# A change to a kernel

A Trainium2 kernel in Tile for eight cores. Each change is traced through the code before it is run; then its result is given, and at the end why.

## The reference

~~~python
import jax, jax.numpy as jnp
from jax import lax
import numpy as np
D_MODEL = 2048
BATCH = 1
SEQ = 256
DEPTH = 1
GDN_HEADS = 16
GDN_HEAD_K = 128
GDN_HEAD_V = 128
GDN_CONV = 4
GDN_CHUNK = 64
QK_W = GDN_HEADS * GDN_HEAD_K
V_W = GDN_HEADS * GDN_HEAD_V
SC_WIDTH = 2048
SC_CONV = 3
D_FF = -(-8 * D_MODEL // (3 * 256)) * 256
EPS = 1e-6
IN_SIZES = (QK_W, QK_W, V_W, V_W, GDN_HEADS, GDN_HEADS, SC_WIDTH, SC_WIDTH, SC_WIDTH, D_MODEL, D_MODEL)
IN_WIDTH = sum(IN_SIZES)
kernel_name = "hybrid_gdn_shortconv_gated_merge"
def rms_norm(x, g):
    xf = x.astype(jnp.float32)
    y = xf * lax.rsqrt(jnp.mean(xf * xf, axis=-1, keepdims=True) + EPS)
    return (y * g.astype(jnp.float32)).astype(x.dtype)
def l2_norm(x):
    return x * lax.rsqrt(jnp.sum(x * x, axis=-1, keepdims=True) + EPS)
def partition(t, sizes):
    out, start = [], 0
    for s in sizes:
        out.append(t[..., start:start + s])
        start += s
    return out
def causal_dwconv(x, w):
    K = w.shape[0]
    T = x.shape[1]
    xp = jnp.pad(x, ((0, 0), (K - 1, 0), (0, 0)))
    y = xp[:, 0:T] * w[0]
    for i in range(1, K):
        y = y + xp[:, i:i + T] * w[i]
    return y
def gated_delta_chunked(q, k, v, g, beta):
    Bn, T, H, Dk = q.shape
    Dv = v.shape[-1]
    C = GDN_CHUNK
    N = T // C
    def to_chunks(t):
        t = jnp.moveaxis(t, 2, 1)
        return t.reshape(t.shape[:2] + (N, C) + t.shape[3:])
    q, k, v, g, beta = map(to_chunks, (q * (Dk ** -0.5), k, v, g, beta))
    g = jnp.cumsum(g, axis=-1)
    causal = jnp.tril(jnp.ones((C, C), dtype=bool))
    strict = jnp.tril(jnp.ones((C, C), dtype=bool), -1)
    decay = jnp.exp(jnp.where(causal, g[..., :, None] - g[..., None, :], -jnp.inf))
    k_beta = k * beta[..., None]
    a_low = jnp.where(strict, jnp.einsum('bhnid,bhnjd->bhnij', k_beta, k) * decay, 0.0)
    t_mat = a_low + jnp.eye(C, dtype=a_low.dtype)
    rhs = jnp.concatenate([v * beta[..., None], k_beta * jnp.exp(g)[..., None]], axis=-1)
    sol = lax.linalg.triangular_solve(t_mat, rhs, left_side=True, lower=True, unit_diagonal=True)
    u, w = sol[..., :Dv], sol[..., Dv:]
    attn_intra = jnp.einsum('bhnid,bhnjd->bhnij', q, k) * decay
    q_dec = q * jnp.exp(g)[..., None]
    g_last = g[..., -1]
    k_dec = k * jnp.exp(g_last[..., None] - g)[..., None]
    def step(S, xs):
        q_c, k_c, u_c, w_c, attn_c, gl_c = xs
        v_new = u_c - jnp.einsum('bhcd,bhdv->bhcv', w_c, S)
        o = jnp.einsum('bhcd,bhdv->bhcv', q_c, S) + jnp.einsum('bhij,bhjv->bhiv', attn_c, v_new)
        S = S * jnp.exp(gl_c)[..., None, None] + jnp.einsum('bhcd,bhcv->bhdv', k_c, v_new)
        return S, o
    xs = tuple(jnp.moveaxis(t, 2, 0) for t in (q_dec, k_dec, u, w, attn_intra, g_last))
    S0 = jnp.zeros((Bn, H, Dk, Dv), dtype=jnp.float32)
    _, o = lax.scan(step, S0, xs)
    o = jnp.moveaxis(o, 0, 2).reshape(Bn, H, T, Dv)
    return jnp.moveaxis(o, 1, 2)
def gdn_branch(q, k, v, z, b, a, conv_w, A_log, dt_bias, norm_g):
    Bn, T, _ = q.shape
    dtype = q.dtype
    qkv = jax.nn.silu(causal_dwconv(jnp.concatenate([q, k, v], axis=-1), conv_w))
    q, k, v = partition(qkv.astype(jnp.float32), (QK_W, QK_W, V_W))
    q = l2_norm(q.reshape(Bn, T, GDN_HEADS, GDN_HEAD_K))
    k = l2_norm(k.reshape(Bn, T, GDN_HEADS, GDN_HEAD_K))
    v = v.reshape(Bn, T, GDN_HEADS, GDN_HEAD_V)
    beta = jax.nn.sigmoid(b.astype(jnp.float32))
    g = -jnp.exp(A_log.astype(jnp.float32)) * jax.nn.softplus(a.astype(jnp.float32) + dt_bias.astype(jnp.float32))
    o = gated_delta_chunked(q, k, v, g, beta)
    o = rms_norm(o, norm_g) * jax.nn.silu(z.reshape(Bn, T, GDN_HEADS, GDN_HEAD_V).astype(jnp.float32))
    return o.reshape(Bn, T, V_W).astype(dtype)
def setup_float32(seed: int = 0) -> dict:
    key = jax.random.key(0)
    ks = jax.random.split(key, 17)
    L = DEPTH
    nrm = lambda k, shape, fan_in: jax.random.normal(k, shape, jnp.float32) * (fan_in ** -0.5)
    gain = lambda k, shape: 1.0 + 0.02 * jax.random.normal(k, shape, jnp.float32)
    return {
        "x": jax.random.normal(ks[0], (BATCH, SEQ, D_MODEL), jnp.float32),
        "ln_mix_g": gain(ks[1], (L, D_MODEL)),
        "w_in": nrm(ks[2], (L, D_MODEL, IN_WIDTH), D_MODEL),
        "conv_qkv_w": nrm(ks[3], (L, GDN_CONV, 2 * QK_W + V_W), GDN_CONV),
        "A_log": jnp.log(jax.random.uniform(ks[4], (L, GDN_HEADS), jnp.float32, 1.0, 16.0)),
        "dt_bias": 0.1 * jax.random.normal(ks[5], (L, GDN_HEADS), jnp.float32),
        "gdn_norm_g": gain(ks[6], (L, GDN_HEAD_V)),
        "w_proj_a": nrm(ks[7], (L, V_W, D_MODEL), V_W),
        "conv_sc_w": nrm(ks[8], (L, SC_CONV, SC_WIDTH), SC_CONV),
        "w_proj_b": nrm(ks[9], (L, SC_WIDTH, D_MODEL), SC_WIDTH),
        "w_out": nrm(ks[10], (L, D_MODEL, D_MODEL), D_MODEL),
        "ln_ffn_g": gain(ks[11], (L, D_MODEL)),
        "w_gate": nrm(ks[12], (L, D_MODEL, D_FF), D_MODEL),
        "w_up": nrm(ks[13], (L, D_MODEL, D_FF), D_MODEL),
        "w_down": nrm(ks[14], (L, D_FF, D_MODEL), D_FF),
        "ln_final_g": gain(ks[15], (D_MODEL,)),
    }
def reference_float32(x, ln_mix_g, w_in, conv_qkv_w, A_log, dt_bias, gdn_norm_g, w_proj_a, conv_sc_w,
              w_proj_b, w_out, ln_ffn_g, w_gate, w_up, w_down, ln_final_g):
    h = x
    for l in range(DEPTH):
        xn = rms_norm(h, ln_mix_g[l])
        proj = jnp.einsum('btd,de->bte', xn, w_in[l])
        q, k, v, z, b, a, sc_b, sc_c, sc_h, gate_a, gate_b = partition(proj, IN_SIZES)
        o_a = gdn_branch(q, k, v, z, b, a, conv_qkv_w[l], A_log[l], dt_bias[l], gdn_norm_g[l])
        o_b = sc_b * causal_dwconv(sc_c * sc_h, conv_sc_w[l])
        merged = (jax.nn.sigmoid(gate_a) * jnp.einsum('btv,vd->btd', o_a, w_proj_a[l])
                  + jax.nn.sigmoid(gate_b) * jnp.einsum('btc,cd->btd', o_b, w_proj_b[l]))
        h = h + jnp.einsum('btd,de->bte', merged, w_out[l])
        hn = rms_norm(h, ln_ffn_g[l])
        ff = jax.nn.silu(jnp.einsum('btd,df->btf', hn, w_gate[l])) * jnp.einsum('btd,df->btf', hn, w_up[l])
        h = h + jnp.einsum('btf,fd->btd', ff, w_down[l])
    return rms_norm(h, ln_final_g)
_drawn_inputs = setup_float32
def setup_float32(seed=0):
    import zlib
    import numpy as np
    out = dict(_drawn_inputs(seed))
    spreads = {}
    factors = {'dt_bias': 8.0, 'gdn_norm_g': 8.0, 'ln_ffn_g': 4.446, 'ln_final_g': 2.748}
    for name, (base, spread) in spreads.items():
        noise = np.random.default_rng([zlib.crc32(name.encode()), seed]).standard_normal(out[name].shape)
        drawn = base * np.exp(spread * noise) if base else spread * noise
        out[name] = __import__('jax').numpy.asarray(drawn.astype(out[name].dtype))
    for name, factor in factors.items():
        out[name] = (out[name] * factor).astype(out[name].dtype)
    return out
def setup_inputs():
    return {k: jnp.asarray(v).astype(jnp.bfloat16) for k, v in setup_float32(0).items()}
def reference(**inputs):
    out = reference_float32(**{k: v.astype(jnp.float32) for k, v in inputs.items()})
    return jax.tree.map(lambda v: v.astype(jnp.bfloat16), out)
~~~

## The kernel

This version passes the check below.

~~~python
import numpy as np
import ml_dtypes
import concourse.bass as bass
from concourse import mybir
AX = ("core_a", "core_b", "hbm")
BF = mybir.dt.bfloat16
F32 = mybir.dt.float32
AF = mybir.ActivationFunctionType
OP = mybir.AluOpType
AXX = mybir.AxisListType.X
D = 2048
KT = 16
EPS = 1e-6
GROUPS = [list(range(8))]
def input_shard_spec():
    col = (None, None, AX)
    return {
        "w_proj_a": col,
        "w_proj_b": col,
        "w_out": col,
        "w_gate": col,
        "w_up": col,
        "w_down": col,
        "conv_sc_w": col,
        "A_log": (None, AX),
        "dt_bias": (None, AX),
        "ln_ffn_g": (None, AX),
        "ln_final_g": (AX,),
    }
def _consts():
    i = np.arange(128)
    cols = []
    cols.append(np.eye(128))
    cols.append(np.ones((128, 128)))
    cols.append((i[:, None] <= i[None, :]) * 1.0)
    cols.append(np.where(i[:, None] <= i[None, :], 0.0, -1e30))
    low = lambda m: -1.0 * (
        (i[:, None] // (2 * m) == i[None, :] // (2 * m))
        & ((i[:, None] // m) % 2 == 1)
        & ((i[None, :] // m) % 2 == 0)
    )
    cols.append(low(1).T)
    for m in (2, 4, 8, 16, 32, 64):
        cols.append(low(m))
    return np.concatenate(cols, axis=1).astype(ml_dtypes.bfloat16)
def kernel(tc, ins, outs):
    nc = tc.nc
    out = outs[0]
    V, A, G, PE, SP = nc.vector, nc.scalar, nc.gpsimd, nc.tensor, nc.sync
    x = ins["x"][0]
    w_in = ins["w_in"][0]
    wa, wb, wo = ins["w_proj_a"][0], ins["w_proj_b"][0], ins["w_out"][0]
    wg, wu, wd = ins["w_gate"][0], ins["w_up"][0], ins["w_down"][0]
    cdram = nc.inline_tensor(_consts(), name="gdn_consts")
    import contextlib
    es = contextlib.ExitStack()
    with es, nc.allow_non_contiguous_dma(reason="small parameter loads"), nc.allow_low_precision(reason="bf16 operands"):
        per = es.enter_context(tc.sbuf_pool(name="per", bufs=1))
        wpool = es.enter_context(tc.sbuf_pool(name="w8", bufs=6))
        def P(shape, dt, name):
            return per.tile(shape, dt, name=name)
        wgu = P([128, KT, 1408], BF, "wgu")
        ex = [P([128, 8, 2, 128], BF, f"ex{i}") for i in range(6)]
        ob_all, oa_all, mg_all = ex[0:2], ex[2:4], ex[4:6]
        h_all = [P([128, 8, 256], BF, f"h_all{h}") for h in range(2)]
        s_all = [P([128, 8, 2], BF, f"s_all{h}") for h in range(4)]
        cst = P([128, 11, 128], BF, "cst")
        ident, ones, utri, negm, nm1T = (cst[:, k, :] for k in range(5))
        nmask = {m: cst[:, 5 + k, :] for k, m in enumerate((2, 4, 8, 16, 32, 64))}
        xT_own = P([128, 2, 256], BF, "xT_own")
        vec = P([128, 49], F32, "vec")
        gmix, cw, csc, ng, gffn = vec[:, 0:16], vec[:, 16:40], vec[:, 40:46], vec[:, 46:47], vec[:, 47:49]
        gfin = P([128, 256], BF, "gfin")
        hT = [P([128, 2, 128], F32, f"hT{h}") for h in range(2)]
        htok = [P([128, 256], F32, f"htok{h}") for h in range(2)]
        tga = P([128, 2, 256], F32, "tga")
        tgb = P([128, 2, 256], F32, "tgb")
        hpay = [P([128, 256], BF, f"hpay{h}") for h in range(2)]
        mpay = [P([128, 2, 128], BF, f"mpay{h}") for h in range(2)]
        rbc = [P([128, 128], F32, f"rbc{h}") for h in range(2)]
        mhalf = P([128, 4], F32, "mhalf")
        phalf = P([128, 2, 2], F32, "phalf")
        V.memset(mhalf[:], -0.5)
        V.memset(phalf[:], 0.5)
        stA = es.enter_context(contextlib.ExitStack())
        ccA = stA.enter_context(tc.collective(
            replica_groups=GROUPS,
            shared_outs=[t[:] for t in (*ex, *h_all, *s_all)],
            sems=20))
        semA = iter(ccA.sems)
        def rsqrt(dst, src, eps, scale=1.0):
            V.tensor_scalar(dst, src, scale, eps, OP.mult, OP.add)
            return G.tensor_tensor(dst, dst, mhalf[:, 0:dst.shape[1]], op=OP.pow)
        def dep(later, earlier, cls):
            tc.add_manual_dep(later.ins, earlier.ins.name,
                              mybir.DependencyInfo(cls, mybir.DependencyReason.DATA), reason="kernel order")
        def after(later, earlier):
            dep(later, earlier, mybir.DependencyClass.NoSync)
        stream = []
        def wdma(dst, src, ahead=5):
            i = SP.dma_start(out=dst, in_=src)
            if len(stream) >= ahead:
                dep(i, stream[-ahead], mybir.DependencyClass.Sync)
            stream.append(i)
            return i
        def hilo(dst, src):
            V.tensor_scalar(dst[:, 0:1], src, EPS / 8, None, OP.add)
            return V.scalar_tensor_tensor(dst[:, 1:2], src, EPS / 8, dst[:, 0:1], OP.add, OP.subtract)
        def rms(dst, src):
            V.reduce_sum(dst[:], src[:], axis=mybir.AxisListType.XY)
            G.tensor_tensor(dst[:], dst[:], mhalf[:, 0:1], op=OP.pow)
        def allgather(cc, sem, dst, src, pat):
            inc = cc.remote_dma_broadcast_einops(dst, src, remote_sem=sem, repeat=pat)
            cc.wait_inc(sem, inc, acquire=[dst])
        with contextlib.ExitStack() as early:
            ep = early.enter_context(tc.sbuf_pool(name="early", bufs=1))
            def E(shape, dt, name):
                return ep.tile(shape, dt, name=name)
            def T2(shape, name):
                return ep.tile(shape, F32, name=name, tag="f2", bufs=4)
            def T1(shape, name):
                return ep.tile(shape, BF, name=name, tag="b1", bufs=3)
            xt = wpool.tile([128, 2, D], BF, name="xt", tag="w8")
            xnT = E([128, KT, 256], BF, "xnT")
            wab = E([128, KT, 32], BF, "wab")
            warm = T1([128, 512], "warm")
            V.memset(warm[:], 0.0)
            def load_x(c):
                SP.dma_start(out=xt[:, :, c * 512:(c + 1) * 512],
                             in_=x[:, c * 512:(c + 1) * 512].rearrange("(a p) f -> p a f", p=128))
            load_x(0)
            load_x(1)
            vrowA = E([16, 128], BF, "vrowA")
            vrowB = E([9, 128], BF, "vrowB")
            cvr = E([4, 3, 256], BF, "cvr")
            alog = E([128, 2], BF, "alog")
            dtb = E([128, 2], BF, "dtb")
            cv3 = cdram[:, :].rearrange("p (k c) -> p k c", c=128)
            A.dma_start(out=cst[:, 0:2, :], in_=cv3[:, 0:2, :])
            A.dma_start(out=vrowA[:], in_=ins["ln_mix_g"][0].rearrange("(k p) -> k p", p=128))
            pid = nc.partition_id()
            G.dma_start(out=cvr[:], in_=ins["conv_qkv_w"][0].rearrange("t (s e) -> t s e", s=3)[:, :, bass.ds(pid * 256, 256)])
            G.dma_start(out=alog[:], in_=ins["A_log"][0].partition_broadcast(128))
            G.dma_start(out=dtb[:], in_=ins["dt_bias"][0].partition_broadcast(128))
            G.dma_start(out=vrowB[0:6, :], in_=ins["conv_sc_w"][0].rearrange("t (h c) -> (t h) c", h=2))
            G.dma_start(out=vrowB[6:7, :], in_=ins["gdn_norm_g"][:, :])
            G.dma_start(out=vrowB[7:9, :], in_=ins["ln_ffn_g"][0].rearrange("(h c) -> h c", h=2))
            G.dma_start(out=gfin[:], in_=ins["ln_final_g"][:].partition_broadcast(128))
            xo = E([128, 2, 256], BF, "xo")
            def load_sq(src, name):
                t = wpool.tile([128, KT, 256], BF, name=name, tag="w8")
                for qd in range(4):
                    wdma(t[:, qd * 4:(qd + 1) * 4, :], src[qd * 512:(qd + 1) * 512, :].rearrange("(k p) c -> p k c", p=128))
                return t
            def load_in(off, name):
                return load_sq(w_in[:, bass.ds(pid * 256 + off, 256)], name)
            w_k = wpool.tile([128, KT, 256], BF, name="w_k", tag="w8")
            for qd in range(4):
                wdma(w_k[:, qd * 4:(qd + 1) * 4, :], w_in[qd * 512:(qd + 1) * 512, bass.ds(pid * 256 + 2048, 256)].rearrange("(k p) c -> p k c", p=128))
                if qd < 2:
                    load_x(qd + 2)
            wdma(wab[:], w_in[:, 8192:8224].rearrange("(k p) c -> p k c", p=128))
            w_v = load_in(4096, "w_v")
            wdma(cst[:, 2:, :], cv3[:, 2:, :])
            w_q = load_in(0, "w_q")
            w_z = load_in(6144, "w_z")
            wdma(xo[:], x[:, bass.ds(pid * 256, 256)].rearrange("(a p) f -> p a f", p=128))
            w_ga = load_in(14368, "w_ga")
            w_c = load_in(8224 + 2048, "w_c")
            w_h = load_in(8224 + 4096, "w_h")
            w_b = load_in(8224, "w_b")
            w_gb = load_in(14368 + 2048, "w_gb")
            w_pa = load_sq(wa, "w_pa")
            w_pb = load_sq(wb, "w_pb")
            w_o = load_sq(wo, "w_o")
            GOFF = (0, 512, 1024)
            for blk, wdt in ((0, 256), (1, 256), (2, 192)):
                for gu, src in ((0, wg), (1, wu)):
                    o = GOFF[blk] + gu * wdt
                    for qd in range(4):
                        wdma(wgu[:, qd * 4:(qd + 1) * 4, o:o + wdt],
                             src[qd * 512:(qd + 1) * 512, blk * 256:blk * 256 + wdt].rearrange("(k p) c -> p k c", p=128),
                             2)
            ps1 = early.enter_context(tc.psum_pool(name="psA", bufs=1))
            def proj_ps(name):
                return ps1.tile([128, 2, 256], F32, name=name, tag="proj", bufs=3)
            def big_ps(name, shape=(128, 4, 128), dt=F32):
                return ps1.tile(list(shape), dt, name=name, tag="big", bufs=3)
            def inv_ps(name, a, shape):
                return ps1.tile(list(shape), F32, name=name, tag=f"inv{a}", bufs=1)
            tsl = lambda a: slice(a * 128, (a + 1) * 128)
            A.preload_act_table_set("natural_log_exp_and_others")
            wps = proj_ps("wps")
            for i in range(6):
                PE.matmul(wps[:].rearrange("p a t -> p (a t)"), warm[:, 0:128], warm[:], start=True, stop=True)
            gps0 = big_ps("gps0", (128, 16), BF)
            PE.transpose(gps0[:], vrowA[:], ident[0:16, 0:16])
            V.tensor_copy(gmix, gps0[:])
            for c in range(4):
                tp = big_ps("tpx", (128, 4, 256), BF)
                for k in range(4):
                    for a in range(2):
                        PE.transpose(tp[:, k, tsl(a)], xt[:, a, (c * 4 + k) * 128:(c * 4 + k + 1) * 128], ident)
                if c % 2 == 0:
                    V.tensor_tensor(xnT[:, c * 4:c * 4 + 4, :], tp[:], gmix[:, c * 4:c * 4 + 4].unsqueeze(2).to_broadcast([128, 4, 256]), OP.mult)
                else:
                    for k in range(4):
                        A.activation(xnT[:, c * 4 + k, :], tp[:, k, :], AF.Copy, scale=gmix[:, c * 4 + k:c * 4 + k + 1])
            ss = E([128, 2, 4], F32, "ss")
            rs = E([128, 2], F32, "rs")
            junkA = T1([128, 512], "junkA")
            junkV = T1([128, 512], "junkV")
            for c in range(4):
                sl = slice(c * 512, (c + 1) * 512)
                V.scalar_tensor_tensor(junkV[:], xt[:, 0, sl], 1.0, xt[:, 0, sl], OP.mult, OP.mult, accum_out=ss[:, 0, c:c + 1])
                A.activation(junkA[:], xt[:, 1, sl], AF.Square, accum_out=ss[:, 1, c:c + 1])
            V.reduce_sum(rs[:], ss[:], axis=AXX)
            pw = rsqrt(rs[:], rs[:], EPS, 1.0 / D)
            rb = E([128, 256], F32, "rb")
            rb2 = E([128, 256], F32, "rb2")
            def row_broadcast(dst, src, n):
                dgf = T2([128, n, 128], "dgf")
                dg = T1([128, 2, n, 128], "dg")
                for i in range(n):
                    V.tensor_scalar(dgf[:, i, :], ident, src[:, i:i + 1], None, OP.mult)
                V.tensor_copy(dg[:, 0], dgf[:])
                V.tensor_tensor(dg[:, 1], dgf[:], dg[:, 0], OP.subtract)
                rp = big_ps("rp", (128, n * 128))
                for i in range(2):
                    PE.matmul(rp[:], ones, dg[:, i].rearrange("p n t -> p (n t)"), start=(i == 0), stop=(i == 1))
                A.activation(dst, rp[:], AF.Copy)
            row_broadcast(rb[:], rs, 2)
            A.activation(rb2[:], rb[:], AF.Square)
            rbb = rb[:].unsqueeze(1).to_broadcast([128, 2, 256])
            def proj(w, name):
                ps = proj_ps(name)
                for ct in range(2):
                    for k in range(KT):
                        PE.matmul(ps[:, ct, :], w[:, k, ct * 128:(ct + 1) * 128], xnT[:, k, :], start=(k == 0), stop=(k == KT - 1))
                return ps
            kps = [proj_ps(f"kps{ct}") for ct in range(2)]
            for k in range(KT):
                for ct in range(2):
                    PE.matmul(kps[ct][:, 0, :], w_k[:, k, ct * 128:(ct + 1) * 128], xnT[:, k, :], start=(k == 0), stop=(k == KT - 1))
            kps = [t[:, 0, :] for t in kps]
            abps = big_ps("abps", (128, 2, 32))
            for a in range(2):
                for k in range(KT):
                    PE.matmul(abps[:, a, :], xnT[:, k, tsl(a)], wab[:, k, :], start=(k == 0), stop=(k == KT - 1))
            ab = E([128, 2, 2, 2], F32, "ab")
            abv = abps[:].rearrange("p a (j e) -> p a j e", j=2)[:, :, :, bass.ds(pid * 2, 2)]
            for a in range(2):
                V.tensor_scalar(ab[:, a], abv[:, a], rs[:, a:a + 1], None, OP.mult)
            b_, a_ = ab[:, :, 0, :], ab[:, :, 1, :]
            pst = big_ps("pst", (128, 40), BF)
            for s in range(3):
                for h in range(2):
                    i = s * 2 + h
                    PE.transpose(pst[:, i * 4:i * 4 + 4], cvr[:, s, h * 128:(h + 1) * 128], ident[0:4, 0:4])
            PE.transpose(pst[:, 24:33], vrowB[:], ident[0:9, 0:9])
            V.tensor_copy(vec[:, 16:49], pst[:, 0:33])
            beta = E([128, 2, 2], F32, "beta")
            e0 = A.activation(beta[:], b_, AF.Exp, scale=-1.0)
            nega = E([128, 2], F32, "nega")
            after(A.activation(nega[:], alog[:], AF.Exp), e0)
            V.tensor_scalar(nega[:], nega[:], -1.0, None, OP.mult)
            V.tensor_scalar(beta[:], beta[:], 1.0, None, OP.add)
            V.reciprocal(beta[:], beta[:])
            y = E([128, 2, 2], F32, "y")
            V.tensor_tensor(y[:], a_, dtb[:].unsqueeze(1).to_broadcast([128, 2, 2]), OP.add)
            sp = E([128, 2, 2], F32, "sp")
            A.activation(sp[:], y[:], AF.Abs)
            A.activation(sp[:], sp[:], AF.Exp, scale=-1.0)
            A.activation(sp[:], sp[:], AF.Ln, bias=1.0)
            V.scalar_tensor_tensor(sp[:], y[:], 0.0, sp[:], OP.max, OP.add)
            gg = E([128, 2, 2], F32, "gg")
            V.tensor_tensor(gg[:], sp[:], nega[:].unsqueeze(1).to_broadcast([128, 2, 2]), OP.mult)
            ghi = E([128, 2, 2], BF, "ghi")
            glo = E([128, 2, 2], BF, "glo")
            V.tensor_copy(ghi[:], gg[:])
            V.tensor_tensor(glo[:], gg[:], ghi[:], OP.subtract)
            gbc = ep.tile([128, 2, 4, 128], BF, name="gbc", tag="f2", bufs=4)
            G.tensor_copy(gbc[:, 0], ghi[:].rearrange("p a h -> p (a h)").unsqueeze(2).to_broadcast([128, 4, 128]))
            G.tensor_copy(gbc[:, 1], glo[:].rearrange("p a h -> p (a h)").unsqueeze(2).to_broadcast([128, 4, 128]))
            gps = big_ps("gps", (128, 3, 2))
            for a in range(2):
                PE.matmul(gps[:, a, :], utri, ghi[:, a, :], start=True, stop=False)
                PE.matmul(gps[:, a, :], utri, glo[:, a, :], start=False, stop=True)
            PE.matmul(gps[:, 2, :], ones, ghi[:, 0, :], start=True, stop=False)
            PE.matmul(gps[:, 2, :], ones, glo[:, 0, :], start=False, stop=True)
            Gc = E([128, 3, 2], F32, "Gc")
            V.tensor_copy(Gc[:], gps[:])
            grow = big_ps("grow")
            for u in range(4):
                PE.matmul(grow[:, u, :], gbc[:, 0, u, :], utri, start=True, stop=False)
                PE.matmul(grow[:, u, :], gbc[:, 1, u, :], utri, start=False, stop=True)
            DT = E([128, 4, 128], F32, "DT")
            for u in range(4):
                V.scalar_tensor_tensor(DT[:, u, :], grow[:, u, :], Gc[:, u // 2, u % 2:u % 2 + 1], negm, OP.subtract, OP.add)
            e1 = A.activation(DT[:], DT[:], AF.Exp)
            eGrow = E([128, 2, 128], F32, "eGrow")
            e2 = A.activation(eGrow[:], grow[:, 2:4, :], AF.Exp)
            neG = E([128, 2], F32, "neG")
            e3 = A.activation(neG[:], Gc[:, 1, :], AF.Exp)
            V.tensor_scalar(neG[:], neG[:], -1.0, None, OP.mult)
            kd = E([128, 2], F32, "kd")
            V.tensor_tensor(kd[:], Gc[:, 2, :], Gc[:, 0, :], OP.subtract)
            e4 = A.activation(kd[:], kd[:], AF.Exp)
            tbl = A.preload_act_table_set("silu_and_others")
            for e in (e1, e2, e3, e4):
                after(tbl, e)
            def evac_pre(ps, name):
                pre = ep.tile([128, 2, 259], BF, name=name + "_pre", tag="pre", bufs=3)
                G.memset(pre[:, :, 0:3], 0.0)
                for h in range(2):
                    V.tensor_tensor(pre[:, h, 3:], ps[h], rb[:], OP.mult)
                return pre
            def conv_silu(pre, s, name):
                acc = T2([128, 2, 256], name + "_acc")
                r = E([128, 2, 256], BF, name)
                for h in range(2):
                    c0 = (s * 2 + h) * 4
                    V.tensor_scalar(acc[:, h, :], pre[:, h, 0:256], cw[:, c0:c0 + 1], None, OP.mult)
                    for t in range(1, 4):
                        V.scalar_tensor_tensor(acc[:, h, :], pre[:, h, t:t + 256], cw[:, c0 + t:c0 + t + 1], acc[:, h, :], OP.mult, OP.add)
                    after(A.activation(r[:, h, :], acc[:, h, :], AF.Silu), tbl)
                return r
            kpre = evac_pre(kps, "k")
            kT = conv_silu(kpre, 1, "kT")
            ksq = T1([128, 2, 256], "ksq")
            for h in range(2):
                A.activation(ksq[:, h, :], kT[:, h, :], AF.Square)
            KK = big_ps("KK")
            for h in range(2):
                for a in range(2):
                    PE.matmul(KK[:, a * 2 + h, :], kT[:, h, tsl(a)], kT[:, h, tsl(a)], start=True, stop=True)
            kss = big_ps("kss", (128, 2, 2))
            for u in range(4):
                a, h = u // 2, u % 2
                PE.matmul(kss[:, a, h:h + 1], ksq[:, h, tsl(a)], ones[:, 0:1], start=True, stop=True)
            nk2 = E([128, 2, 2], F32, "nk2")
            V.tensor_scalar(nk2[:], kss[:], EPS, None, OP.add)
            snk = E([128, 2, 2], F32, "snk")
            G.tensor_tensor(snk[:], nk2[:], phalf[:], op=OP.pow)
            c1 = E([128, 2, 2], F32, "c1")
            V.reciprocal(c1[:], nk2[:])
            V.tensor_tensor(c1[:], c1[:], beta[:], OP.mult)
            AT = E([128, 4, 128], BF, "AT")
            XX = [E([128, 2, 2, 128], BF, f"XX{a}") for a in range(2)]
            levels = (2, 4, 8, 16, 32, 64)
            Zn = {(m, a): E([128, 2, 128], BF, f"Zn{m}_{a}") for m in levels for a in range(2)}
            for m in levels:
                for a in range(2):
                    after(G.memset(Zn[m, a][:], 0.0), pw)
            def bc2(m):
                return m.unsqueeze(1).to_broadcast([128, 2, 128])
            for a in range(2):
                for h in range(2):
                    u = a * 2 + h
                    V.scalar_tensor_tensor(AT[:, u, :], KK[:, u, :], c1[:, a, h:h + 1], DT[:, u, :], OP.mult, OP.mult)
                t1 = T1([128, 2, 128], f"t1_{a}")
                V.tensor_tensor(t1[:], AT[:, 2 * a:2 * a + 2, :], bc2(nm1T), OP.mult)
                V.tensor_tensor(XX[a][:, 1], t1[:], bc2(ident), OP.add)
                xp = inv_ps("xp0", a, (128, 2, 128))
                for h in range(2):
                    PE.matmul(xp[:, h, :], XX[a][:, 1, h, :], ident, start=True, stop=True)
                A.activation(XX[a][:, 0], xp[:], AF.Copy)
            def par(ap, m, odd):
                return ap.rearrange("p (b two m) -> p b two m", two=2, m=m)[:, :, odd, :]
            def par2(ap, m, odd):
                return ap.rearrange("p h (b two m) -> p h b two m", two=2, m=m)[:, :, :, odd, :]
            def cmp2(ap, m):
                return ap.rearrange("p h (b m) -> p h b m", m=m)
            for m in levels:
                for a in range(2):
                    zp = inv_ps("zp", a, (128, 2, 64))
                    for h in range(2):
                        PE.matmul(zp[:, h, :], AT[:, 2 * a + h, :], par(XX[a][:, 0, h, :], m, 0), start=True, stop=True)
                    mk = par(nmask[m], m, 0).unsqueeze(1).to_broadcast([128, 2, 64 // m, m])
                    V.tensor_tensor(par2(Zn[m, a][:], m, 0), cmp2(zp[:], m), mk, OP.mult)
                    xp = inv_ps("xp", a, (128, 2, 2, 64))
                    if m < 64:
                        for h in range(2):
                            PE.matmul(xp[:, 0, h, :], XX[a][:, 1, h, :], par(Zn[m, a][:, h, :], m, 0), start=True, stop=True)
                    for h in range(2):
                        PE.matmul(xp[:, 1, h, :], Zn[m, a][:, h, :], par(XX[a][:, 1, h, :], m, 1), start=True, stop=True)
                    for w in ((0, 1) if m < 64 else (1,)):
                        dst = par2(XX[a][:, w], m, w)
                        V.tensor_tensor(dst, dst, cmp2(xp[:, w], m), OP.add)
            vps2 = proj(w_v, "vps2")
            vT = conv_silu(evac_pre([vps2[:, h, :] for h in range(2)], "v"), 2, "vT")
            vtp = big_ps("vtp", (128, 8, 128), BF)
            for h in range(2):
                for a in range(2):
                    PE.transpose(vtp[:, 4 + a * 2 + h, :], kT[:, h, tsl(a)], ident)
            for h in range(2):
                for a in range(2):
                    PE.transpose(vtp[:, a * 2 + h, :], vT[:, h, tsl(a)], ident)
            vtok = E([128, 4, 128], BF, "vtok")
            kdec = E([128, 2, 128], BF, "kdec")
            kneg = E([128, 2, 128], BF, "kneg")
            for h in range(2):
                A.activation(kneg[:, h, :], vtp[:, 6 + h, :], AF.Copy, scale=neG[:, h:h + 1])
                A.activation(kdec[:, h, :], vtp[:, 4 + h, :], AF.Copy, scale=kd[:, h:h + 1])
            for u in range(4):
                A.activation(vtok[:, u, :], vtp[:, u, :], AF.Copy, scale=snk[:, u // 2, u % 2:u % 2 + 1])
            qps = proj(w_q, "qps")
            qT = conv_silu(evac_pre([qps[:, h, :] for h in range(2)], "q"), 0, "qT")
            qsq = E([128, 2, 256], BF, "qsq")
            A.activation(qsq[:], qT[:], AF.Square, scale=float(np.sqrt(EPS * 128 * 128)))
            yp = inv_ps("yp", 0, (128, 2, 128))
            u0 = E([128, 2, 128], BF, "u0")
            u1 = E([128, 2, 128], BF, "u1")
            for h in range(2):
                PE.matmul(yp[:, h, :], XX[0][:, 1, h, :], vtok[:, h, :], start=True, stop=True)
            for h in range(2):
                V.tensor_scalar(u0[:, h, :], yp[:, h, :], c1[:, 0, h:h + 1], None, OP.mult)
            wps1 = inv_ps("wps1", 1, (128, 2, 128))
            for h in range(2):
                PE.matmul(wps1[:, h, :], kneg[:, h, :], XX[1][:, 1, h, :], start=True, stop=True)
            wT = E([128, 2, 128], BF, "wT")
            A.activation(wT[:], wps1[:], AF.Copy)
            sps = inv_ps("sps", 0, (128, 2, 128))
            for h in range(2):
                PE.matmul(sps[:, h, :], kdec[:, h, :], u0[:, h, :], start=True, stop=True)
            S = E([128, 2, 128], BF, "S")
            A.activation(S[:], sps[:], AF.Copy)
            yp1 = inv_ps("yp1", 1, (128, 2, 128))
            for h in range(2):
                PE.matmul(yp1[:, h, :], XX[1][:, 1, h, :], vtok[:, 2 + h, :], start=True, stop=False)
                PE.matmul(yp1[:, h, :], wT[:, h, :], S[:, h, :], start=False, stop=True)
            for h in range(2):
                V.tensor_scalar(u1[:, h, :], yp1[:, h, :], c1[:, 1, h:h + 1], None, OP.mult)
            KQ = big_ps("KQ")
            for u in range(4):
                a, h = u // 2, u % 2
                PE.matmul(KQ[:, u, :], kT[:, h, tsl(a)], qT[:, h, tsl(a)], start=True, stop=True)
            atT = E([128, 4, 128], BF, "atT")
            V.tensor_tensor(atT[:], KQ[:], DT[:], OP.mult)
            qdT = E([128, 2, 128], BF, "qdT")
            V.tensor_tensor(qdT[:], qT[:, :, 128:256], eGrow[:], OP.mult)
            zps = proj(w_z, "zps")
            zs = T2([128, 2, 256], "zs")
            A.activation(zs[:], zps[:], AF.Copy)
            G.tensor_tensor(zs[:], zs[:], rbb, op=OP.mult)
            after(A.activation(zs[:], zs[:], AF.Silu), tbl)
            V.tensor_scalar(zs[:], zs[:], ng, float(np.sqrt(128.0)), OP.mult, OP.mult)
            gaps = proj(w_ga, "gaps")
            A.activation(tga[:], gaps[:], AF.Copy)
            G.tensor_tensor(tga[:], tga[:], rbb, op=OP.mult)
            after(A.activation(tga[:], tga[:], AF.Tanh, scale=0.5), tbl)
            oa = [E([128, 2, 128], BF, f"oa{a}") for a in range(2)]
            for a in range(2):
                oT = inv_ps(f"oT{a}", a, (128, 2, 128))
                for h in range(2):
                    if a == 0:
                        PE.matmul(oT[:, h, :], u0[:, h, :], atT[:, h, :], start=True, stop=True)
                    else:
                        PE.matmul(oT[:, h, :], S[:, h, :], qdT[:, h, :], start=True, stop=False)
                        PE.matmul(oT[:, h, :], u1[:, h, :], atT[:, 2 + h, :], start=False, stop=True)
                osq = T1([128, 2, 128], f"osq{a}")
                A.activation(osq[:], oT[:], AF.Square)
                oss = big_ps("oss", (128, 2))
                for h in range(2):
                    PE.matmul(oss[:, h:h + 1], qsq[:, h, tsl(a)], ones[:, 0:1], start=True, stop=False)
                    PE.matmul(oss[:, h:h + 1], osq[:, h, :], ones[:, 0:1], start=False, stop=True)
                ro = E([128, 2], F32, f"ro{a}")
                rsqrt(ro[:], oss[:], EPS * 128 * 128 * EPS)
                dro = T1([128, 2, 128], f"dro{a}")
                for h in range(2):
                    V.tensor_scalar(dro[:, h, :], ident, ro[:, h:h + 1], None, OP.mult)
                oz = T2([128, 2, 128], f"oz{a}")
                V.tensor_tensor(oz[:], oT[:], zs[:, :, tsl(a)], OP.mult)
                rop = inv_ps("rop", a, (128, 256))
                PE.matmul(rop[:], ones, dro[:].rearrange("p h t -> p (h t)"), start=True, stop=True)
                V.tensor_tensor(oa[a][:], rop[:].rearrange("p (h t) -> p h t", h=2), oz[:], OP.mult)
                allgather(ccA, next(semA), oa_all[a][:], oa[a][:], "R p j t -> S p R j t")
            cps = proj(w_c, "cps")
            c_sb = T2([128, 2, 256], "c_sb")
            A.activation(c_sb[:], cps[:], AF.Copy)
            G.tensor_tensor(c_sb[:], c_sb[:], rb2[:].unsqueeze(1).to_broadcast([128, 2, 256]), op=OP.mult)
            hps = proj(w_h, "hps")
            ypre = E([128, 2, 258], F32, "ypre")
            G.memset(ypre[:, :, 0:2], 0.0)
            V.tensor_tensor(ypre[:, :, 2:], hps[:], c_sb[:], OP.mult)
            yc = T2([128, 2, 256], "yc")
            for h in range(2):
                V.tensor_scalar(yc[:, h, :], ypre[:, h, 0:256], csc[:, h:h + 1], None, OP.mult)
                for t in range(1, 3):
                    V.scalar_tensor_tensor(yc[:, h, :], ypre[:, h, t:t + 256], csc[:, 2 * t + h:2 * t + h + 1], yc[:, h, :], OP.mult, OP.add)
            V.tensor_tensor(yc[:], yc[:], rbb, OP.mult)
            bps = proj(w_b, "bps")
            ob = [E([128, 2, 128], BF, f"ob{h}") for h in range(2)]
            for hf in range(2):
                V.tensor_tensor(ob[hf][:], bps[:, :, tsl(hf)], yc[:, :, tsl(hf)], OP.mult)
                allgather(ccA, next(semA), ob_all[hf][:], ob[hf][:], "R p j t -> S p R j t")
            gbps = proj(w_gb, "gbps")
            V.tensor_tensor(tgb[:], gbps[:], rbb, OP.mult)
            after(A.activation(tgb[:], tgb[:], AF.Tanh, scale=0.5), tbl)
            xop = big_ps("xop", (128, 2, 256), BF)
            for ct in range(2):
                for a in range(2):
                    PE.transpose(xop[:, ct, tsl(a)], xo[:, a, ct * 128:(ct + 1) * 128], ident)
            V.tensor_copy(xT_own[:], xop[:])
            def half(w, src, hf, name, evac):
                for ct in range(2):
                    ps = (proj_ps if ct else big_ps)(name)
                    ps = ps[:, 0, 0:128]
                    for k in range(KT):
                        PE.matmul(ps, w[:, k, ct * 128:(ct + 1) * 128], src[hf][:, k // 2, k % 2, :], start=(k == 0), stop=(k == KT - 1))
                    evac(ct, ps)
            for hf in range(2):
                m1 = T2([128, 2, 128], f"m1_{hf}")
                tb = T2([128, 2, 128], f"tb{hf}")
                def evac_a(ct, ps):
                    V.scalar_tensor_tensor(m1[:, ct], tga[:, ct, tsl(hf)], 1.0, ps, OP.add, OP.mult)
                def evac_b(ct, ps):
                    V.scalar_tensor_tensor(tb[:, ct], tgb[:, ct, tsl(hf)], 1.0, ps, OP.add, OP.mult)
                    V.tensor_tensor(mpay[hf][:, ct], m1[:, ct], tb[:, ct], OP.add)
                half(w_pa, oa_all, hf, "pa", evac_a)
                half(w_pb, ob_all, hf, "pb", evac_b)
                allgather(ccA, next(semA), mg_all[hf][:], mpay[hf][:], "R p j t -> S p R j t")
            for hf in range(2):
                hsq = T1([128, 2, 128], f"hsq{hf}")
                def evac_h(ct, ps):
                    V.scalar_tensor_tensor(hT[hf][:, ct], ps, 0.5, xT_own[:, ct, tsl(hf)], OP.mult, OP.add)
                    V.tensor_scalar(hpay[hf][:, ct * 128:(ct + 1) * 128], hT[hf][:, ct], gffn[:, ct:ct + 1], None, OP.mult)
                    A.activation(hsq[:, ct], hT[hf][:, ct], AF.Square, scale=float(D) ** -0.5)
                half(w_o, mg_all, hf, "ho", evac_h)
                allgather(ccA, next(semA), h_all[hf][:], hpay[hf][:], "R p f -> S p R f")
                hs = big_ps("hs", (128, 1))
                for ct in range(2):
                    PE.matmul(hs[:], hsq[:, ct, :], ones[:, 0:1], start=(ct == 0), stop=(ct == 1))
                hss = E([128, 2], BF, f"hss{hf}")
                hilo(hss[:], hs[:])
                allgather(ccA, next(semA), s_all[hf][:], hss[:], "R p f -> S p R f")
            wds = []
            wdr = wd.rearrange("(r x) c -> r x c", r=8)
            for q in range(3):
                t = wpool.tile([128, 2, 8, 256], BF, name=f"wd{q}", tag="w8")
                for j in range(2):
                    ct = 2 * q + j
                    n = 128 if ct < 5 else 64
                    for r in range(2):
                        wdma(t[0:n, j, 4 * r:4 * r + 4, :], wdr[4 * r:4 * r + 4, ct * 128:ct * 128 + n, :].rearrange("r p c -> p r c"), 3)
                wds.append(t)
            ff = [ex[0:3], ex[3:6]]
            pay = [[E([128, 2, 128], BF, f"fp{h}{c}") for c in range(3)] for h in range(2)]
            for h in range(2):
                G.memset(pay[h][2][64:128, 1, :], 0.0)
            def gate_up(hf, pr):
                hx = h_all[hf]
                rhs = lambda k: hx[:, k // 2, (k % 2) * 128:(k % 2) * 128 + 128]
                gp = ps1.tile([128, 4, 128], F32, name="gp", tag="proj", bufs=3)
                for i in range(4 if pr < 2 else 3):
                    c0 = GOFF[pr] + i * 128
                    for k in range(KT):
                        PE.matmul(gp[:, i, :], wgu[:, k, c0:c0 + 128], rhs(k), start=(k == 0), stop=(k == KT - 1))
                if pr == 0:
                    s8 = E([128, 1], F32, f"s8_{hf}")
                    rms(s8, s_all[hf])
                    row_broadcast(rbc[hf][:], s8, 1)
                r = rbc[hf][:]
                tg = T2([128, 2, 128], "tg")
                tu = T2([128, 2, 128], "tu")
                sg = T2([128, 2, 128], "sg")
                py = pay[hf][pr]
                r2 = r.unsqueeze(1).to_broadcast([128, 2, 128])
                lo, hi = slice(0, 64), slice(64, 128)
                if pr < 2:
                    V.tensor_tensor(tg[:], gp[:, 0:2], r2, OP.mult)
                    A.activation(sg[:], tg[:], AF.Silu)
                    V.tensor_tensor(tu[:], gp[:, 2:4], r2, OP.mult)
                    V.tensor_tensor(py[:], sg[:], tu[:], OP.mult)
                else:
                    V.tensor_tensor(tg[:, 0], gp[:, 0], r, OP.mult)
                    V.tensor_tensor(tg[lo, 1], gp[lo, 1], r[lo], OP.mult)
                    A.activation(sg[:, 0], tg[:, 0], AF.Silu)
                    A.activation(sg[lo, 1], tg[lo, 1], AF.Silu)
                    V.tensor_tensor(tu[lo, 0], gp[hi, 1], r[hi], OP.mult)
                    V.tensor_tensor(tu[hi, 0], gp[lo, 2], r[lo], OP.mult)
                    V.tensor_tensor(tu[lo, 1], gp[hi, 2], r[hi], OP.mult)
                    V.tensor_tensor(py[:, 0], sg[:, 0], tu[:, 0], OP.mult)
                    V.tensor_tensor(py[lo, 1], sg[lo, 1], tu[lo, 1], OP.mult)
                allgather(ccA, next(semA), ff[hf][pr][:], py[:], "R p j t -> S p R j t")
            fence, fin_ops = [], []
            def down(hf):
                dp = big_ps("dp", (128, 256))
                n = 0
                for ct in range(6):
                    kk = slice(0, 64) if ct == 5 else slice(0, 128)
                    for r in range(8):
                        i = PE.matmul(dp[:], ff[hf][ct // 2][kk, r, ct % 2, :], wds[ct // 2][kk, ct % 2, r, :], start=(n == 0), stop=(n == 47))
                        if n == 0 and fence:
                            after(i, fence[0])
                        n += 1
                fence[:] = [i]
                return dp
            for pr in range(3):
                for hf in range(2):
                    gate_up(hf, pr)
                if pr == 0:
                    identf = E([128, 128], F32, "identf")
                    V.tensor_copy(identf[:], ident)
                    for hf in range(2):
                        hp = big_ps("hp", (128, 256))
                        for ct in range(2):
                            PE.transpose(hp[:, ct * 128:(ct + 1) * 128], hT[hf][:, ct, :], identf[:])
                        V.tensor_copy(htok[hf][:], hp[:])
            opay = [E([128, 256], BF, f"opay{h}") for h in range(2)]
            for hf in range(2):
                dp = down(hf)
                h2 = T2([128, 256], f"h2_{hf}")
                i = V.tensor_tensor(h2[:], dp[:], htok[hf][:], OP.add)
                for f in fin_ops:
                    after(i, f)
                hj = T1([128, 256], f"hj{hf}")
                os_ = E([128, 1], F32, f"os{hf}")
                oss_ = E([128, 2], BF, f"oss{hf}")
                A.activation(hj[:], h2[:], AF.Square, scale=float(D) ** -0.5, accum_out=os_[:])
                hilo(oss_[:], os_[:])
                V.tensor_tensor(opay[hf][:], h2[:], gfin[:], OP.mult)
                oall, sall = h_all[hf], s_all[2 + hf]
                allgather(ccA, next(semA), sall[:], oss_[:], "R p f -> S p R f")
                allgather(ccA, next(semA), oall[:], opay[hf][:], "R p f -> S p R f")
                so = E([128, 1], F32, f"so{hf}")
                rms(so, sall)
                fin = wpool.tile([128, 8, 256], BF, name=f"fin{hf}", tag="w8")
                rows = slice(hf * 128, (hf + 1) * 128)
                of = out[0, rows, :].rearrange("p (r c) -> p r c", r=8)
                oa_v = oall[:].rearrange("p r c -> p (r c)")
                fv = fin[:].rearrange("p r c -> p (r c)")
                fin_ops = []
                for lo, hi in ((0, 640), (640, 1280)):
                    fin_ops.append(V.tensor_scalar(fv[:, lo:hi], oa_v[:, lo:hi], so[:], None, OP.mult))
                    SP.dma_start(out=out[0, rows, lo:hi], in_=fv[:, lo:hi])
                for lo, hi in ((1280, 1664), (1664, 2048)):
                    A.activation(fv[:, lo:hi], oa_v[:, lo:hi], AF.Copy, scale=so[:])
                    A.dma_start(out=out[0, rows, lo:hi], in_=fv[:, lo:hi])
~~~

## The check

Each version is built for the chip and then run in the instruction-level simulator with its race detector on. The run must end, and the outputs must be finite and agree with the reference within bounds. A version can fail by a data race, a semaphore race, a deadlock, NaN or inf, wrong values, a read of memory that it has not written, or a refusal by the build. The simulator fills memory that was never written with NaN and refuses most reads of bytes that still belong to an earlier tile. Tile gives a tile its slot at its first write; tiles of one tag take their slots in the order in which the code first writes them, while other ready work may be reordered; a deadlock over slots is found when the kernel is built. The race detector takes semaphore waits and drains, with what follows from them, as order. Queue order serves between TensorE's matmuls and transposes, except in the row-tile case below; on another engine it does not order a compute instruction's write after an earlier compute instruction's read, whatever the distance. It also counts as data races, when nothing orders them, two engines on one PSUM bank and 32-partition quadrant, reads included; two matmuls from different row tiles of one tiling mode into one bank and quadrant; and two Pool instructions in which different Q7 cores both read or both write the same 16 partitions, the cores being counted from each operand's start partition. A wait on an engine's compute instruction covers its earlier compute instructions. Most reads of SBUF or PSUM bytes last written under another tensor's name are refused, padding included.

## Change 1, to the kernel above

~~~diff
--- before.py
+++ after.py
@@ -173,14 +173,11 @@
             w_pa = load_sq(wa, "w_pa")
             w_pb = load_sq(wb, "w_pb")
             w_o = load_sq(wo, "w_o")
-            GOFF = (0, 512, 1024)
-            for blk, wdt in ((0, 256), (1, 256), (2, 192)):
-                for gu, src in ((0, wg), (1, wu)):
-                    o = GOFF[blk] + gu * wdt
-                    for qd in range(4):
-                        wdma(wgu[:, qd * 4:(qd + 1) * 4, o:o + wdt],
-                             src[qd * 512:(qd + 1) * 512, blk * 256:blk * 256 + wdt].rearrange("(k p) c -> p k c", p=128),
-                             2)
+            for o, src, c0, wdt, kp in ((0, wg, 256, 448, 2), (448, wu, 256, 448, 2), (896, wg, 0, 256, 4), (1152, wu, 0, 256, 4)):
+                for k in range(0, KT, kp):
+                    wdma(wgu[:, k:k + kp, o:o + wdt],
+                         src[k * 128:(k + kp) * 128, c0:c0 + wdt].rearrange("(k p) c -> p k c", p=128), 3)
+            GCOL = ((896, 1024, 1152, 1280), (0, 128, 448, 576), (256, 384, 768))
             ps1 = early.enter_context(tc.psum_pool(name="psA", bufs=1))
             def proj_ps(name):
                 return ps1.tile([128, 2, 256], F32, name=name, tag="proj", bufs=3)
@@ -534,16 +531,16 @@
                 hss = E([128, 2], BF, f"hss{hf}")
                 hilo(hss[:], hs[:])
                 allgather(ccA, next(semA), s_all[hf][:], hss[:], "R p f -> S p R f")
-            wds = []
             wdr = wd.rearrange("(r x) c -> r x c", r=8)
-            for q in range(3):
+            wds = [None] * 3
+            for q in (1, 2, 0):
                 t = wpool.tile([128, 2, 8, 256], BF, name=f"wd{q}", tag="w8")
                 for j in range(2):
                     ct = 2 * q + j
                     n = 128 if ct < 5 else 64
                     for r in range(2):
                         wdma(t[0:n, j, 4 * r:4 * r + 4, :], wdr[4 * r:4 * r + 4, ct * 128:ct * 128 + n, :].rearrange("r p c -> p r c"), 3)
-                wds.append(t)
+                wds[q] = t
             ff = [ex[0:3], ex[3:6]]
             pay = [[E([128, 2, 128], BF, f"fp{h}{c}") for c in range(3)] for h in range(2)]
             for h in range(2):
@@ -552,11 +549,10 @@
                 hx = h_all[hf]
                 rhs = lambda k: hx[:, k // 2, (k % 2) * 128:(k % 2) * 128 + 128]
                 gp = ps1.tile([128, 4, 128], F32, name="gp", tag="proj", bufs=3)
-                for i in range(4 if pr < 2 else 3):
-                    c0 = GOFF[pr] + i * 128
+                for i, c0 in enumerate(GCOL[pr]):
                     for k in range(KT):
                         PE.matmul(gp[:, i, :], wgu[:, k, c0:c0 + 128], rhs(k), start=(k == 0), stop=(k == KT - 1))
-                if pr == 0:
+                if pr == 1:
                     s8 = E([128, 1], F32, f"s8_{hf}")
                     rms(s8, s_all[hf])
                     row_broadcast(rbc[hf][:], s8, 1)
@@ -587,7 +583,7 @@
             def down(hf):
                 dp = big_ps("dp", (128, 256))
                 n = 0
-                for ct in range(6):
+                for ct in (2, 3, 4, 5, 0, 1):
                     kk = slice(0, 64) if ct == 5 else slice(0, 128)
                     for r in range(8):
                         i = PE.matmul(dp[:], ff[hf][ct // 2][kk, r, ct % 2, :], wds[ct // 2][kk, ct % 2, r, :], start=(n == 0), stop=(n == 47))
@@ -596,10 +592,10 @@
                         n += 1
                 fence[:] = [i]
                 return dp
-            for pr in range(3):
+            for pr in (1, 2, 0):
                 for hf in range(2):
                     gate_up(hf, pr)
-                if pr == 0:
+                if pr == 1:
                     identf = E([128, 128], F32, "identf")
                     V.tensor_copy(identf[:], ident)
                     for hf in range(2):
~~~

### Trace

1. The diff, hunk by hunk.
 - Hunk 1 replaces `GOFF` and the block loads of `wgu` ([128, 16, 1408] BF) with four bands `(o, src, c0, wdt, kp)`, sets `ahead` to 3 and adds `GCOL`.
 - Hunk 2 loads the `wd` tiles (tag "w8", bufs=6) in order 1, 2, 0 into a preset list.
 - Hunk 3 makes `gate_up` take its column starts from `GCOL[pr]`, and moves `rms` and `row_broadcast` to `pr == 1`.
 - Hunk 4 makes `down` walk ct as 2, 3, 4, 5, 0, 1.
 - Hunk 5 runs `gate_up` for pr 1, 2, 0, with `identf` and `htok` after pr 1. The `ff` destinations in `ex` are therefore filled in another order.

2. Load bounds. D_FF is 22*256 = 5632, so each core holds 704 columns of `w_gate` and `w_up`. The bands are:
 - `wgu` 0..447 = gate 256..703
 - `wgu` 448..895 = up 256..703
 - `wgu` 896..1151 = gate 0..255
 - `wgu` 1152..1407 = up 0..255
 Sources end at 256+448 = 704 and destinations at 1152+256 = 1408, so nothing is out of bounds. For kp = 2 the k starts are 0, 2, ..., 14, with rows up to 16*128 = 2048; for kp = 4 they are 0, 4, 8, 12. Every byte of `wgu` is written once under that name, so no NaN reaches the matmuls.

3. Is the `wdma` chain still acyclic? `dep(i, stream[-ahead], ...)` always points to a DMA earlier on SP: 16 + 8 = 24 transfers now against 24 before. With ahead 3 each waits for the transfer three back. The edge points backward, so no cycle arises from it.

4. What must the three column lists of `gate_up` deliver? For pr < 2 `gp[:, 0:2]` is gate and `gp[:, 2:4]` is up, for the same 256 features.
 - pr 1: `(0, 128, 448, 576)` is gate 256..383, gate 384..511, up 256..383, up 384..511. These match.
 - pr 0: `(896, 1024, 1152, 1280)` is gate 0..127, gate 128..255, up 0..127, up 128..255. These match.

5. pr 2, from `(256, 384, 768)`. The consuming lines fix what is needed: `tg[:, 0]` from `gp[:, 0]` is gate 512..639; `tg[lo, 1]` from `gp[lo, 1]` is gate 640..703; `tu[lo, 0]` from `gp[hi, 1]` must be up 512..575; `tu[hi, 0]` from `gp[lo, 2]` must be up 576..639; `tu[lo, 1]` from `gp[hi, 2]` must be up 640..703.
 - Start 256: `wgu` 256..383 = gate 512..639. Right.
 - Start 768: `wgu` 768..895 = up 256+(768-448) = 576 through 703. Right for both halves of `gp[:, 2]`.
 - Start 384: `wgu` 384..511. The first 64 columns, 384..447, are gate 640..703. The last 64, 448..511, are the start of the up band, up 256..319.
 So `gp[hi, 1]` receives up 256..319 where up 512..575 is needed. The latter lies at 704..767, and no entry of pr 2 reaches it. In the old layout start 1024+128 = 1152 covered gate 640..703 at 1152..1215 and then up 512..575 at 1216..1279, because that block was gate 192 beside up 192. The wider band breaks that adjacency.

6. Effect. `V.tensor_tensor(tu[lo, 0], gp[hi, 1], r[hi], OP.mult)` puts the wrong up features against gate 512..575. `py[:, 0]` rows 0..63 are then silu(gate 512..575) * up(256..319). That is 64 of 704 features on each of the eight cores, about 9 %, gathered into `ff[hf][2]` and multiplied in `down` by the `wd` rows of 512..575. Replaced independent products give an error near sqrt(2 * 0.09), about 0.43 of the FFN term's size. `ln_ffn_g` carries the factor 4.446, so gate and up have spread near 4.4 and the FFN term outweighs the residual. The final norm does not remove such an error. All values stay finite.

7. Could a hang or race come first? The "w8" tiles are first written as xt, k, v, q, z, ga, c, h, b, gb, pa, pb, o, wd1, wd2, wd0, fin0, fin1. With six slots wd1 needs the slot of `w_h` or an earlier tile, wd2 that of `w_b`, wd0 that of `w_gb`, and `fin0` that of `w_pa`. All of these are last read before the FFN, so a later load never waits on its own consumer.

8. `wds[q] = t` fills all three entries before `down`. Rows 64..127 of wd2's second half stay unwritten, but ct 5 has `kk = slice(0, 64)`. In `down`, n is 0 at ct 2 and reaches 47 at the last r of ct 1, so start and stop flags fall on the first and last matmul.

9. Do later passes read `rbc` before it is written? `if pr == 1:` now fires in the first trip for each hf, ahead of `r = rbc[hf][:]`. Names `s8_0` and `s8_1` are made once each. `identf` and `htok` precede `down`. The "f2", "b1", "proj" and "big" tiles come in the same sequence as before.

10. Do peers overwrite `ex` too early? `ff[0][1]` is `ex[1]` (`ob_all[1]`) and `ff[1][1]` is `ex[4]` (`mg_all[0]`); these are now filled first. A sender reaches hf 1 only with `h_all[1]` gathered. Each peer's `hpay[1]` follows its hf 1 `w_o` matmuls, and the Trainium skill says of TensorE that matmuls start and complete in program order, so the earlier hf 0 reads of `mg_all[0]` are finished. For `ex[1]`, `h_all[0]` follows `half(w_o, ..., 0)`, which the code places after `half(w_pb, ob_all, 1)`. The collective's own readiness handling is outside the printed lines, so this ordering rests on PE emission order. The semaphore count stays 2+2+2+2+2+6+4 = 20.

11. Weighing. The layout change leaves loads, slots and gathers apparently sound; step 10 is a possible but unlikely failure. Step 5 is certain on every schedule: `GCOL[2][1] = 384` straddles into up 256..319. The run should end with finite outputs that differ far beyond bf16 rounding, so wrong values is the forecast.

Verdict before the run: it gives wrong values (chance of passing: 3 in 100).

### Result

The version gave wrong values.

~~~text
AssertionError: relative error 4.182379e-01 > 2e-2
assert 0.41823792705696083 < 0.02
~~~

## Trying a fix

Step 5 found this fault, and step 6 its size: the reported 4.182379e-01 against 2e-2 matches the estimate of 0.43. `GCOL[2][1] = 384` gives `gp[hi, 1]` up 256..319. A fourth start, 704, supplies up 512..575 and keeps the wide bands.

~~~diff
--- before.py
+++ after.py
@@ -178,5 +178,5 @@
                     wdma(wgu[:, k:k + kp, o:o + wdt],
                          src[k * 128:(k + kp) * 128, c0:c0 + wdt].rearrange("(k p) c -> p k c", p=128), 3)
-            GCOL = ((896, 1024, 1152, 1280), (0, 128, 448, 576), (256, 384, 768))
+            GCOL = ((896, 1024, 1152, 1280), (0, 128, 448, 576), (256, 384, 768, 704))
             ps1 = early.enter_context(tc.psum_pool(name="psA", bufs=1))
             def proj_ps(name):
@@ -574,5 +574,5 @@
                     A.activation(sg[:, 0], tg[:, 0], AF.Silu)
                     A.activation(sg[lo, 1], tg[lo, 1], AF.Silu)
-                    V.tensor_tensor(tu[lo, 0], gp[hi, 1], r[hi], OP.mult)
+                    V.tensor_tensor(tu[lo, 0], gp[lo, 3], r[lo], OP.mult)
                     V.tensor_tensor(tu[hi, 0], gp[lo, 2], r[lo], OP.mult)
                     V.tensor_tensor(tu[lo, 1], gp[hi, 2], r[hi], OP.mult)
~~~

Start 704 reads `wgu` 704..831, up 512..639, so `gp[lo, 3]` holds the missing up 512..575. The columns lie inside the loaded up band. The fourth block fills `gp` to 2 KiB, one bank, as for pr 0 and 1; the unused halves are never read. The remaining risk is a fault in the new order of fills of `ex`, hidden by the value error; it looks small. Chance of passing: 90 in 100.

The patched version passed the check.

The pass confirms that start 704 supplies up 512..575; the patched version was not run on a chip. The patch cures the fault and keeps the four bands, the load order and the pr order 1, 2, 0. It adds 16 matmuls per half for the fourth block, whose upper 64 columns, 768..831, the third block already covers. No other printed slice needs mending.

## Why change 1 failed

The rule comes from the code: `wgu[:, k, c0:c0 + 128]` takes 128 consecutive columns, and the consuming lines fix which features each partition half must hold. Before the change, gate 192 beside up 192 in the third block protected these lines, since a slice could cross from the end of one into the start of the other.

A chip would be harmed too: the program itself selects the wrong columns (not run).

The trace in hindsight. The forecast was right. Step 5 decided it by mapping the starts onto the bands, and step 6 sized the error. The recounts hold: 24 transfers before and after, 704 columns per core, 48 matmuls per `down`, 20 semaphores. Step 10 rested on PE emission order and left the collective's unprinted readiness handling open. It called that a possible failure, not a fault; the patched version keeps the same pr order 1, 2, 0 and the same `ff` buffers and ran without a race, which settles it for the simulator only. The slot question of step 7 is likewise settled for the build, since the patched version keeps the load order.

To carry over. When a weight tile's bands are regrouped, map every 128-column slice back to source features and check both partition halves against the line that consumes them, above all where a slice crosses a band edge.
